# A change to a kernel

A Trainium2 kernel in Tile. Each change is traced through the code before it is run; then its result is given, and at the end why.

## The inputs

From the reference program:

~~~python
D_MODEL = 2048
BATCH = 1
SEQ = 128
DEPTH = 1
DEC_BATCH = 1
DEC_SEQ = 256
PAST_LEN = 128
GRID_W = 64
HEAD_DIM = 128
W_A = D_MODEL // 4
W_B = D_MODEL // 4
W_C = D_MODEL // 4
W_D = D_MODEL // 4
N_HEADS_A = W_A // HEAD_DIM
N_HEADS_B = W_B // HEAD_DIM
N_GROUPS_D = 4
GROUP_D = W_D // N_GROUPS_D
POOL_WINDOWS = (2, 4, 8, 16)
CHUNK_A = 64
CHUNK_B = 128
CONV_W = 3
D_FF = 5632
EPS = 1e-6
SPLIT_SIZES = (W_A,) * 5 + (W_B,) * 2 + (W_C,) * 3 + (W_D,)
D_IN = sum(SPLIT_SIZES)
SPLIT_POINTS = [int(v) for v in np.cumsum(SPLIT_SIZES)[:-1]]
kernel_name = 'hymba_style_diffusion_hgrn2_sgu_conv_pool_step'
_first_inputs = setup_inputs
_narrow_inputs = setup_inputs
~~~

The reference program's inputs, by name, type and shape:

~~~text
x_prompt: float32 [1, 128, 2048]
x_sample: float32 [1, 256, 2048]
c: float32 [1, 2048]
state_hgrn: float32 [1, 1, 2, 4, 128, 128]
c_ctx: float32 [2048]
w_ada: float32 [1, 2048, 12288]
b_ada: float32 [1, 12288]
norm_mix: float32 [1, 2048]
norm_ffn: float32 [1, 2048]
w_in: float32 [1, 2048, 5632]
lb_logits: float32 [1, 2, 512]
hgrn_norm: float32 [1, 512]
sgu_norm: float32 [1, 512]
w_sgu: float32 [1, 4, 128, 128]
b_sgu: float32 [1, 4, 128]
w_conv_c: float32 [1, 3, 512]
w_pool: float32 [1, 4, 128, 128]
pool_scale: float32 [1, 512]
w_out: float32 [1, 2048, 2048]
w_up: float32 [1, 2048, 11264]
w_conv_ffn: float32 [1, 3, 11264]
w_down: float32 [1, 5632, 2048]
norm_final: float32 [2048]
~~~

## The kernel

This version passes the check below.

~~~python
import numpy as np
import concourse.bass as bass
import concourse.tile as tile
from concourse import mybir
from concourse._compat import with_exitstack
F32 = mybir.dt.float32
F32R = mybir.dt.float32r
U8 = mybir.dt.uint8
AF = mybir.ActivationFunctionType
ALU = mybir.AluOpType
PSUM = bass.MemoryType.PSUM
P = 128
D = 2048
KD = D // P
T = 384
TP = 128
TS = 256
NG = 3
D_FF = 5632
GRID_W = 64
EPS = 1e-6
RANGES = ((0, TP, 0), (TP, T, 1))
WINDOWS = (2, 4, 8, 16)
LEVELS = (1, 2, 4, 8, 16, 32, 64)
PAD = 8
PW = PAD + TP + 2 * PAD + TS + PAD
OFF = (PAD, PAD + TP + 2 * PAD)
W_V, W_GBV, W_U, W_DX, W_CC, W_CH, W_CB, W_H0 = range(8)
N_WIN = 11
ROUNDS = ((0, 2), (2, 6), (6, 16))
ADA_PE = ((3, (0, 1)), (2, (1,)), (4, (0, 1)))
ADA_DVE = ((2, (0, 1)), (5, (0, 1, 2, 3)))
PARTS = ((0, 16), (16, 14), (30, 14))
SMALLS = (
    ("c", 32), ("norm_mix", 16), ("norm_ffn", 16), ("norm_final", 16), ("b_ada", 96),
    ("hgrn_norm", 4), ("sgu_norm", 4), ("pool_scale", 4), ("lb", 8),
    ("wcc", 12), ("wcf", 264),
)
T_DMA = 1.46
T_MM = 0.165
T_MM512 = 0.218
class Engine:
    def __init__(self, eng, pipe, key, fixed, slow, fast, quick):
        self._e, self._p, self._k = eng, pipe, key
        self._f, self._s, self._q, self._quick = fixed, slow, fast, quick
    def __getattr__(self, name):
        f = getattr(self._e, name)
        if name == "dma_start":
            return f
        rate = self._q if name in self._quick else self._s
        def call(*args, **kw):
            out = kw["out"] if "out" in kw else args[0]
            n = 1
            for d in out.shape[1:]:
                n *= d
            self._p.book(self._k, self._f + rate * n)
            return f(*args, **kw)
        return call
class Pipe:
    def __init__(self, nc, pools, look_dma, look_split, backlog):
        self.nc = nc
        self.V = Engine(nc.vector, self, "d", 0.075, 1.04e-3, 0.52e-3, ("tensor_copy", "tensor_scalar"))
        self.S = Engine(nc.scalar, self, "a", 0.14, 0.83e-3, 0.83e-3, ())
        self.pools = pools
        self.LD, self.LS = look_dma, look_split
        self.backlog = backlog
        self.chunks = []
        self.threads = []
        self.now = 0.0
        self.clock = {"d": 0.0, "a": 0.0, "q": 0.0}
        self.end = 0.0
    def add(self, **chunk):
        self.chunks.append(chunk)
    def book(self, key, cost):
        self.clock[key] = max(self.clock[key], self.now) + cost
        self.end = max(self.end, self.clock[key])
    def dma(self, c):
        raw = self.pools["raw"].tile([P, 1024], F32, tag="raw", name="raw")
        self.nc.sync.dma_start(raw, c["src"])
        c["raw"] = raw
        self.clock["q"] = max(self.clock["q"], self.now) + T_DMA
        c["there"] = self.clock["q"] + 2.0
    def split(self, c):
        if not c.get("split", True):
            return 0
        def gen():
            c["hi"] = self.pools["hi"].tile([P, 1024], F32R, tag="hi", name="whi")
            c["lo"] = self.pools["lo"].tile([P, 1024], F32R, tag="lo", name="wlo")
            self.S.copy(c["hi"], c["raw"])
            yield
            self.V.tensor_sub(c["lo"], c["raw"], c["hi"].bitcast(F32))
        c["gen"] = gen()
        self.threads.insert(sum(t[0] in self.splits for t in self.threads), [c["gen"], c["there"]])
        self.splits.append(c["gen"])
        return 1
    splits = []
    def spawn(self, gen, delay=0.0):
        self.threads.append([gen, self.clock[delay] + 0.1 if isinstance(delay, str) else self.now + delay])
    def start(self, gen):
        self.spawn(gen)
        self.step(self.threads[-1])
    def step(self, th):
        self.end = self.now
        try:
            wait = next(th[0])
        except StopIteration:
            self.threads.remove(th)
            if th[0] in self.splits:
                self.splits.remove(th[0])
            return False
        th[1] = self.clock[wait] + 0.1 if isinstance(wait, str) else max(self.end, self.now) + (wait or 0.1)
        return True
    def run_threads(self):
        for th in list(self.threads):
            own = th[0] in self.splits
            while th in self.threads and th[1] <= self.now and (own or max(self.clock["d"], self.clock["a"]) - self.now < self.backlog):
                self.step(th)
    def finish(self, gen=None):
        while True:
            left = [th for th in self.threads if gen is None or th[0] is gen]
            if not left:
                return
            for th in left:
                while self.step(th):
                    pass
    def run(self):
        n = len(self.chunks)
        nxt, ahead = 0, 0
        for i in range(-self.LD, n):
            if 0 <= i + self.LD < n:
                self.dma(self.chunks[i + self.LD])
            if i < -1:
                continue
            while nxt < min(n, max(i + 1, min(i + self.LD, n))) and ahead < self.LS + (i >= 0):
                ahead += self.split(self.chunks[nxt])
                nxt += 1
            if i < 0:
                continue
            c = self.chunks[i]
            ahead -= c.get("split", True)
            if c.get("pre"):
                c["pre"]()
            if self.now < c["there"]:
                self.now = c["there"]
                self.run_threads()
            if c.get("gen"):
                self.finish(c["gen"])
            for cost in c["mm"](c):
                self.now += cost
                self.run_threads()
            self.chunks[i] = None
@with_exitstack
def trunk(ctx, tc, a, o):
    nc = tc.nc
    const = ctx.enter_context(tc.tile_pool(name="const", bufs=1))
    wp = ctx.enter_context(tc.tile_pool(name="wp", bufs=1))
    sp = ctx.enter_context(tc.tile_pool(name="sp", bufs=20))
    hp = ctx.enter_context(tc.tile_pool(name="hp", bufs=1))
    tmp = ctx.enter_context(tc.tile_pool(name="tmp", bufs=2))
    psa = ctx.enter_context(tc.tile_pool(name="psa", bufs=5, space=PSUM))
    psm = ctx.enter_context(tc.tile_pool(name="psm", bufs=3, space=PSUM))
    class WPool:
        def __init__(self, bufs):
            self.bufs = bufs
        def tile(self, *args, **kw):
            return wp.tile(*args, bufs=self.bufs, **kw)
    pipe = Pipe(nc, {"raw": WPool(5), "hi": WPool(3), "lo": WPool(3)}, 5, 2, 2.5)
    V, S, G, PE, SY = pipe.V, pipe.S, nc.gpsimd, nc.tensor, nc.sync
    def slot(name, dtype=F32, shape=(P, 4, T)):
        return sp.tile(list(shape), dtype, tag="s", name=name)
    def row_tile(name):
        return tmp.tile([P, T], F32, name=name, tag="t", bufs=3)
    def wide(name):
        return hp.tile([P, 512], F32, name=name, tag="v2", bufs=4)
    def pair(name):
        return hp.tile([P, 2, T], F32, name=name, tag="kq", bufs=6)
    def acc(name):
        return psa.tile([P, 512], F32, tag="acc", name=name)
    def misc(name):
        return psm.tile([P, 512], F32, tag="m", name=name)
    def pe(cost, out, *args, **kw):
        PE.matmul(out, *args, **kw)
        pipe.now += cost
    n_small = sum(n for _, n in SMALLS)
    x = [slot(f"x{i}") for i in range(4)]
    sm = const.tile([P, n_small], F32, name="sm")
    posr = const.tile([P, 32], F32, name="posr")
    pos = wide("pos")
    misc_c = const.tile([P, 2 * P], F32, name="misc_c")
    def load_x(i, t, q):
        q.dma_start(t, a["xT"][i * 512:(i + 1) * 512].rearrange("(k p) t -> p k t", p=P))
    load_x(0, x[0], SY)
    SY.dma_start(posr, a["pos_r"].rearrange("p k c -> p (k c)"))
    SY.dma_start(sm, a["smalls"])
    S.dma_start(misc_c, a["misc"])
    load_x(1, x[1], SY)
    S.dma_start(pos, a["pos_c"].rearrange("p k c -> p (k c)"))
    load_x(2, x[2], SY)
    load_x(3, x[3], SY)
    ident = misc_c[:, 0:P]
    ones = misc_c[:, P:2 * P]
    one1 = misc_c[:, P:P + 1]
    at, off = {}, 0
    for name, n in SMALLS:
        at[name] = sm[:, off:off + n]
        off += n
    cvec = at["c"].rearrange("p (k v) -> p k v", v=2)
    b_ada = at["b_ada"].rearrange("p (i k) -> p i k", k=KD)
    wcc = at["wcc"].rearrange("p (m w) -> p m w", w=3)
    wcf = at["wcf"].rearrange("p (m w) -> p m w", w=3)
    eps = const.tile([P, 1], F32, name="eps")
    G.memset(eps, EPS)
    mhalf = const.tile([P, 4], F32, name="mhalf")
    G.memset(mhalf, -0.5)
    masks = const.tile([P, 8, P], U8, name="masks")
    mix = {}
    sqacc = const.tile([P, T], F32, name="sqacc")
    mods = const.tile([P, 6, KD, 2], F32, name="mods")
    def late_constants():
        for i in range(2):
            m = wide("mload")
            G.dma_start(m, a["masks"][:, 512 * i:512 * (i + 1)])
            V.tensor_copy(masks[:, 4 * i:4 * i + 4].rearrange("p l t -> p (l t)"), m)
    def mixer_weights():
        t = slot("mixw", shape=(P, 12, P))
        mix["wsT"], mix["wpl"], mix["bsg"] = t[:, 0:4], t[:, 4:8], t[:, 8:12]
        G.dma_start(mix["wsT"], a["w_sguT"].rearrange("h s p -> s h p"))
        G.dma_start(mix["wpl"], a["w_pool"].rearrange("g i o -> i g o"))
        G.dma_start(mix["bsg"], a["b_sgu"].rearrange("(o n) -> o n", o=1).to_broadcast([P, 512]).rearrange("q (h p) -> q h p", h=4))
    def mixer_state():
        mix["st0"] = slot("st0", shape=(P, 8, P))
        G.dma_start(mix["st0"], a["state"].rearrange("d h k v -> k (d h) v"))
    lb8 = at["lb"]
    lbt = const.tile([P, 4, 8], F32, name="lbt")
    V.tensor_max(lbt[:, 0], lb8, lb8)
    V.tensor_sub(lbt[:, 1], lb8, lbt[:, 0])
    S.activation(lbt[:, 2], lbt[:, 1], AF.Exp)
    V.reciprocal(lbt[:, 3], lbt[:, 2])
    V.tensor_mul(lbt[:, 2], lbt[:, 2], lbt[:, 3])
    lb = lbt[:, 0]
    V.tensor_sub(lb, lbt[:, 2], lbt[:, 2])
    omlb = lbt[:, 1]
    V.tensor_scalar(out=omlb, in0=lb, scalar1=-1.0, scalar2=1.0, op0=ALU.mult, op1=ALU.add)
    pick = const.tile([P, 64], F32, name="pick")
    G.memset(pick, 0.0)
    G.memset(pick[:, 31:32], 1.0)
    svp = const.tile([P, 64], F32, name="svp")
    V.memset(svp, 0.0)
    sv = svp[:, 0:2 * KD].rearrange("p (k v) -> p k v", v=2)
    S.activation(sv, cvec, AF.Silu)
    def mean_square_rows(ps, sq):
        for g in range(NG):
            pe(0.21, ps[:, g:g + 1], sq[:, g * P:(g + 1) * P], one1, start=True, stop=True)
    def rstd_of(ps, n, count, name):
        r = tmp.tile([P, n], F32, name=f"{name}_r")
        V.tensor_scalar(out=r, in0=ps[:, 0:n], scalar1=1.0 / count, scalar2=EPS, op0=ALU.mult, op1=ALU.add)
        q = tmp.tile([P, n], F32, name=f"{name}_q")
        G.tensor_tensor(out=q, in0=r, in1=mhalf[:, 0:n], op=ALU.pow)
        return q
    def diags(q):
        out = []
        for g in range(NG):
            dg = tmp.tile([P, P], F32, name="dg", bufs=3)
            V.tensor_scalar(out=dg, in0=ident, scalar1=q[:, g:g + 1], scalar2=None, op0=ALU.mult)
            out.append(dg)
        return out
    def broadcast_rows(dst, dgs):
        for g in range(NG):
            pe(0.22, dst[:, g * P:(g + 1) * P], ones, dgs[g], start=True, stop=True)
    bc1 = tmp.tile([P, T], F32, name="bc1", bufs=1)
    def add_pos(xt, i, pos, posr):
        lat = xt[:, :, TP:T].rearrange("p k (r c) -> p k r c", c=GRID_W)
        if i < 2:
            add = posr[:, 16 * i:16 * i + 16].rearrange("p (k c) -> p k c", c=4).unsqueeze(3).to_broadcast([P, 4, 4, GRID_W])
        else:
            add = pos[:, 256 * (i - 2):256 * (i - 1)].rearrange("p (k c) -> p k c", c=GRID_W).unsqueeze(2).to_broadcast([P, 4, 4, GRID_W])
        for k in range(4):
            V.tensor_add(lat[:, k], lat[:, k], add[:, k])
    n1 = {}
    def input_squares(i):
        add_pos(x[i], i, pos, posr)
        n1[i] = slot("sq0")
        S.activation(n1[i], x[i], AF.Square)
    def input_sums(i):
        if i == 0:
            n1["ps"] = misc("ps_n1")
        for k in range(4):
            PE.matmul(n1["ps"][:, 0:T], ones, n1[i][:, k], start=i == 0 and k == 0, stop=i == 3 and k == 3)
    def input_norm():
        v1 = row_tile("v1")
        S.activation(v1, n1["ps"][:, 0:T], AF.Sqrt, bias=eps, scale=1.0 / D)
        V.reciprocal(bc1, v1)
    def columns(ps, n, place):
        tr = tmp.tile([P, 8, 32], F32, name="tr")
        V.transpose(tr[:, 0:n].rearrange("p j c -> p (j c)"), ps[:, 0:32 * n])
        j0 = 0
        for i, k0, m in place:
            dst = mods[:, i, k0:k0 + m]
            V.tensor_add(dst, tr[:, j0:j0 + m, 0:2], b_ada[:, i, k0:k0 + m].unsqueeze(2).to_broadcast([P, m, 2]))
            if i in (1, 4):
                nm = at["norm_mix" if i == 1 else "norm_ffn"][:, k0:k0 + m]
                V.scalar_tensor_tensor(out=dst, in0=dst, scalar=1.0, in1=nm.unsqueeze(2).to_broadcast([P, m, 2]), op0=ALU.add, op1=ALU.mult)
            j0 += m
    ada_ps = {}
    def ada_pe(src, key, k0, nk, place, then=None):
        w = 256 // nk
        def mm(c):
            if k0 == 0:
                ada_ps[key] = misc("ps_ada")
            ps = ada_ps[key]
            raw = c["raw"].rearrange("p (k s n) -> p k s n", k=nk, s=4)
            for k in range(k0, k0 + nk):
                for s in range(4):
                    PE.matmul(ps[32 * s:32 * s + 32, 0:w], svp[:, 2 * k:2 * k + 32], raw[:, k - k0, s], start=k == 0, stop=k == KD - 1, tile_position=(0, 32 * s))
                yield 0.07 + w * 0.00167
            if k0 + nk == KD:
                def later():
                    columns(ada_ps.pop(key), w // 32, place)
                    yield
                    if then:
                        yield from then()
                pipe.spawn(later(), 0.2)
        return dict(src=src, mm=mm, split=False)
    def ada_mod_pe(i, halves=(0, 1)):
        return [ada_pe(a["w_ada_pe"][i - 2, h, k], (i, h), k, 1, [(i, 8 * h, 8)]) for h in halves for k in range(KD)]
    ada_acc = {}
    def ada_dve(i, q4, k2):
        def mm(c):
            raw = c["raw"].rearrange("p (k n) -> p k n", k=2)
            if k2 == 0:
                ada_acc[i, q4] = [wide("aacc0"), wide("aacc1")]
            t = ada_acc[i, q4]
            for kk in range(2):
                k = 2 * k2 + kk
                for v in range(2):
                    if k == 0:
                        V.tensor_scalar(out=t[v], in0=raw[:, kk], scalar1=sv[:, k, v:v + 1], scalar2=None, op0=ALU.mult)
                    else:
                        V.scalar_tensor_tensor(out=t[v], in0=raw[:, kk], scalar=sv[:, k, v:v + 1], in1=t[v], op0=ALU.mult, op1=ALU.add)
            if k2 == 7:
                def later():
                    ps = misc("ps_mod")
                    for v in range(2):
                        for s in range(4):
                            PE.matmul(ps[32 * s:32 * s + 32, 0:P], pick[:, 31 - v:63 - v], t[v][:, s * P:(s + 1) * P], start=v == 0, stop=v == 1, tile_position=(0, 32 * s))
                    pipe.now += 0.56
                    yield 0.4
                    columns(ps, 4, [(i, 4 * q4, 4)])
                pipe.spawn(later(), "d")
            yield 0.0
        return dict(src=a["w_ada_dve"][i - 2, q4, k2], mm=mm, split=False)
    def ada_mod_dve(i, q4s):
        return [ada_dve(i, q4, k2) for q4 in q4s for k2 in range(8)]
    def mm_a(out, wh, wl, xh, xl, first, last):
        PE.matmul(out, wh, xh, start=first, stop=False)
        PE.matmul(out, wh, xl, start=False, stop=False)
        PE.matmul(out, wl, xh, start=False, stop=last)
    def mm_b(out, xh, xl, wh, wl, first, last):
        PE.matmul(out, xh, wh, start=first, stop=False)
        PE.matmul(out, xh, wl, start=False, stop=False)
        PE.matmul(out, xl, wh, start=False, stop=last)
    def split_affine(src, hi, lo, A, B, bc):
        t = row_tile("ht")
        V.tensor_mul(t, src, bc)
        yield
        for t0, t1, v in RANGES:
            S.activation(t[:, t0:t1], t[:, t0:t1], AF.Identity, scale=A[:, v:v + 1], bias=B[:, v:v + 1])
        S.copy(hi, t)
        yield
        V.tensor_sub(lo, t, hi.bitcast(F32))
    def split_into(hi, lo, src):
        S.copy(hi, src)
        V.tensor_sub(lo, src, hi.bitcast(F32))
    hh, hl = [None] * 4, [None] * 4
    def h_slots(i, name):
        hh[i] = slot(f"{name}h{i}", F32R)
        hl[i] = slot(f"{name}l{i}", F32R)
    h_done = set()
    def h_make(j):
        if j % 4 == 0:
            h_slots(j // 4, "h")
        yield from split_affine(x[j // 4][:, j % 4], hh[j // 4][:, j % 4], hl[j // 4][:, j % 4], mods[:, 1, j], mods[:, 0, j], bc1)
        h_done.add(j)
    z = {}
    yh, yl = [None] * 4, [None] * 4
    ya = []
    def y_slots(i):
        yh[i] = slot(f"yh{i}", F32R)
        yl[i] = slot(f"yl{i}", F32R)
    def need_h(n):
        while not all(k in h_done for k in range(n)):
            for th in list(pipe.threads):
                pipe.step(th)
    def win_group(grp, rnd, evac):
        k_lo, k_hi = ROUNDS[rnd]
        token_major = grp in (W_V, W_GBV)
        n_acc, width = (NG, 512) if token_major else (4, T)
        accs = []
        out = []
        for k0 in range(k_lo, k_hi, 2):
            def pre(k0=k0):
                if rnd < 2 or grp == 0:
                    need_h(k0 + 2)
                if rnd == 2 and k0 == k_lo:
                    if grp == 0:
                        mixer_weights()
                    if grp == W_CC:
                        late_constants()
                    if grp == W_CB:
                        mixer_state()
            def mm(c, k0=k0):
                if k0 == k_lo:
                    accs.extend(acc(f"acc{m}") for m in range(n_acc))
                    if rnd == 0:
                        z[grp] = slot(f"z{grp}", shape=(P, n_acc, width))
                hi = c["hi"].rearrange("p (k n) -> p k n", k=2)
                lo = c["lo"].rearrange("p (k n) -> p k n", k=2)
                for m in range(n_acc):
                    w = slice(m * P, (m + 1) * P)
                    for kk in range(2):
                        k = k0 + kk
                        xh, xl = hh[k // 4][:, k % 4], hl[k // 4][:, k % 4]
                        if token_major:
                            mm_b(accs[m], xh[:, w], xl[:, w], hi[:, kk], lo[:, kk], k == k_lo, k == k_hi - 1)
                            yield 3 * T_MM512
                        else:
                            mm_a(accs[m][:, 0:T], hi[:, kk, w], lo[:, kk, w], xh, xl, k == k_lo, k == k_hi - 1)
                            yield 3 * T_MM
                    if k0 == k_hi - 2:
                        evac(z[grp], m, accs[m][:, 0:width])
            out.append(dict(src=a["w_in"][grp, k0 // 2], mm=mm, pre=pre))
        return out
    def ev_first(zt, m, t):
        S.copy(zt[:, m], t)
    def ev_add(zt, m, t):
        V.tensor_add(zt[:, m], t, zt[:, m])
    def ev_gbv(zt, m, t):
        ev_add(zt, m, t)
        S.activation(zt[:, m], zt[:, m], AF.Gelu_apprx_tanh)
        if m == NG - 1:
            ms = tmp.tile([P, 4], F32, name="ms")
            for g in range(NG):
                S.activation(wide("junk"), zt[:, g], AF.Square, accum_out=ms[:, g:g + 1])
            q = rstd_of(ms, NG, 512, "sg")
            for g in range(NG):
                S.activation(zt[:, g], zt[:, g], AF.Copy, scale=q[:, g:g + 1])
    def ev_u(zt, m, t):
        ev_add(zt, m, t)
        S.activation(zt[:, m], zt[:, m], AF.Gelu_apprx_tanh)
        if m == 3:
            pipe.spawn(sgu(zt), "a")
    def sgu(u):
        gb = z.pop(W_GBV)
        for h in range(4):
            ps = misc("ps_sgu")
            for g in range(NG):
                pe(0.22, ps[:, g * P:(g + 1) * P], gb[:, g, h * P:(h + 1) * P], mix["wsT"][:, h], start=True, stop=True)
            yield
            t = row_tile("sgt").rearrange("p (g t) -> p g t", g=NG)
            V.scalar_tensor_tensor(out=t, in0=ps[:, 0:T].rearrange("p (g t) -> p g t", g=NG), scalar=at["sgu_norm"][:, h:h + 1],
                                   in1=mix["bsg"][:, h].unsqueeze(1).to_broadcast([P, NG, P]), op0=ALU.mult, op1=ALU.add)
            V.tensor_mul(u[:, h], t.rearrange("p g t -> p (g t)"), u[:, h])
            yield
    def ev_dx(zt, m, t):
        ev_add(zt, m, t)
        if m == 3:
            pipe.spawn(pool(z.pop(W_DX)), "d")
    def pool(d):
        inv = slot("inv")
        G.dma_start(inv.rearrange("p m t -> p (m t)"), a["invcnt"].rearrange("(o n) -> o n", o=1).to_broadcast([P, 4 * T]))
        yield 3.0
        y_slots(3)
        for m in range(4):
            w = WINDOWS[m]
            pad = wide("padx")
            G.memset(pad[:, 0:PW], 0.0)
            for (t0, t1, v) in RANGES:
                S.copy(pad[:, OFF[v]:OFF[v] + t1 - t0], d[:, m, t0:t1])
            yield
            cur, nxt, step = pad, wide("pads"), 1
            while step < w:
                n = PW - 2 * step + 1
                V.tensor_add(nxt[:, 0:n], cur[:, 0:n], cur[:, step:step + n])
                cur, nxt, step = nxt, cur, 2 * step
                yield
            for (t0, t1, v) in RANGES:
                s0 = OFF[v] - w // 2
                V.tensor_mul(nxt[:, t0:t1], cur[:, s0:s0 + t1 - t0], inv[:, m, t0:t1])
            V.tensor_sub(d[:, m], nxt[:, 0:T], d[:, m])
            yield
            ps = misc("ps_pool")
            pe(0.65, ps[:, 0:T], mix["wpl"][:, m], d[:, m], start=True, stop=True)
            sc = at["pool_scale"][:, m:m + 1]
            S.activation(yh[3][:, m], ps[:, 0:T], AF.Identity, scale=sc)
            yield
            V.scalar_tensor_tensor(out=yl[3][:, m], in0=ps[:, 0:T], scalar=sc, in1=yh[3][:, m].bitcast(F32), op0=ALU.mult, op1=ALU.subtract)
            yield
    def conv3(dst, src, w, m):
        for (t0, t1, v) in RANGES:
            V.scalar_tensor_tensor(out=dst[:, t0 + 1:t1], in0=src[:, t0:t1 - 1], scalar=w[:, m, 0:1], in1=dst[:, t0 + 1:t1], op0=ALU.mult, op1=ALU.add)
            V.scalar_tensor_tensor(out=dst[:, t0:t1 - 1], in0=src[:, t0 + 1:t1], scalar=w[:, m, 2:3], in1=dst[:, t0:t1 - 1], op0=ALU.mult, op1=ALU.add)
    def ev_ch(zt, m, t):
        ev_add(zt, m, t)
        V.tensor_mul(z[W_CC][:, m], z[W_CC][:, m], zt[:, m])
        S.activation(zt[:, m], z[W_CC][:, m], AF.Copy, scale=wcc[:, m, 1:2])
        if m == 3:
            pipe.spawn(conv(z[W_CC], zt), "a")
    def conv(cc, yc):
        for m in range(4):
            conv3(yc[:, m], cc[:, m], wcc, m)
            yield
        z.pop(W_CC)
    def ev_cb(zt, m, t):
        ev_add(zt, m, t)
        if m == 3:
            def mul():
                yc = z[W_CH]
                for m in range(4):
                    V.tensor_mul(yc[:, m], yc[:, m], zt[:, m])
                    yield
                z.pop(W_CB)
            pipe.spawn(mul(), "d")
    def ev_head(zt, m, t, hd):
        ev_add(zt, m, t)
        if m in (1, 2):
            c = 4 * (m - 1) + hd
            S.activation(zt[:, m], zt[:, m], AF.Sigmoid)
            S.activation(zt[:, m], zt[:, m], AF.Identity, scale=omlb[:, c:c + 1], bias=lb[:, c:c + 1])
        if m == 3:
            S.activation(zt[:, m], zt[:, m], AF.Silu)
            pipe.spawn(hgrn(zt, hd), "a")
    so = o["state"]
    def hgrn(zt, hd):
        z.pop(W_H0 + hd)
        vt, st0 = z[W_V], mix["st0"]
        Q, F, B = zt[:, 0], zt[:, 1], zt[:, 2]
        wk = slot("hw")
        Vf, Vb, Uf, Ub = wk[:, 0], wk[:, 1], wk[:, 2], wk[:, 3]
        kq = pair("kq")
        KM, QM = kq[:, 0], kq[:, 1]
        S.activation(Vf, F, AF.Copy, scale=-1.0, bias=1.0)
        S.activation(Vb, B, AF.Copy, scale=-1.0, bias=1.0)
        V.tensor_mul(Uf, Q, F)
        V.tensor_mul(Ub, Q, B)
        yield
        V.tensor_add(KM, Vf, Vb)
        yield
        sc = Q.rearrange("p (g t) -> p g t", g=NG)
        def products(km, qm):
            ps = misc("ps_sc")
            for g in range(NG):
                s = slice(g * P, (g + 1) * P)
                pe(0.22, ps[:, s], km[:, s], qm[:, s], start=True, stop=True)
            return ps
        def merge(ps, lev):
            V.copy_predicated(sc, masks[:, lev].unsqueeze(1).to_broadcast([P, NG, P]), ps[:, 0:T].rearrange("p (g t) -> p g t", g=NG))
        def halves(ap, b):
            v = ap.rearrange("p (n two b) -> p n two b", two=2, b=b)
            return v[:, :, 0], v[:, :, 1]
        ps = products(KM, Q)
        yield
        merge(ps, 7)
        yield
        for lev, b in enumerate(LEVELS):
            n = T // (2 * b)
            (vf0, _), (_, vb1) = halves(Vf, b), halves(Vb, b)
            (_, uf1), (ub0, _) = halves(Uf, b), halves(Ub, b)
            (k0, k1), (q0, q1) = halves(KM, b), halves(QM, b)
            S.copy(k0, vf0)
            S.copy(k1, vb1)
            S.copy(q0, ub0)
            S.copy(q1, uf1)
            yield
            ps = products(KM, QM)
            (tf0, tf1), (tb0, tb1) = [[t[:, :, 0:1] for t in halves(y, b)] for y in (F, B)]
            V.tensor_mul(uf1, uf1, tf0.to_broadcast([P, n, b]))
            V.tensor_mul(vf0, vf0, tf1.to_broadcast([P, n, b]))
            V.tensor_mul(ub0, ub0, tb1.to_broadcast([P, n, b]))
            V.tensor_mul(vb1, vb1, tb0.to_broadcast([P, n, b]))
            V.tensor_mul(tf0, tf0, tf1)
            V.tensor_mul(tb0, tb0, tb1)
            yield
            merge(ps, lev)
            yield
        pt = misc("ps_vt")
        for i, (vv, g) in enumerate(((Vf, 0), (Vb, 0), (Vf, 1), (Vb, 2))):
            PE.transpose(pt[:, i * P:(i + 1) * P], vv[:, g * P:(g + 1) * P], ident)
        pipe.now += 0.8
        vT = wide("vT")
        S.copy(vT, pt)
        yield
        pS = misc("ps_st")
        for i, g in enumerate((0, 0, 1, 2)):
            pe(0.22, pS[:, i * P:(i + 1) * P], vT[:, i * P:(i + 1) * P], vt[:, g, hd * P:(hd + 1) * P], start=True, stop=True)
        sn = wide("sn")
        S.copy(sn[:, 0:2 * P], pS[:, 0:2 * P])
        G.dma_start(so[0:2, hd].rearrange("d k v -> k d v"), sn[:, 0:2 * P].rearrange("p (d v) -> p d v", d=2))
        yield
        for d, (tt, g) in enumerate(((F, 1), (B, 2))):
            V.scalar_tensor_tensor(out=sn[:, (2 + d) * P:(3 + d) * P], in0=st0[:, 4 * d + hd], scalar=tt[:, g * P:g * P + 1],
                                   in1=pS[:, (2 + d) * P:(3 + d) * P], op0=ALU.mult, op1=ALU.add)
        yield
        po = misc("ps_o")
        for g in range(NG):
            s = slice(g * P, (g + 1) * P)
            parts = [(vt[:, g, hd * P:(hd + 1) * P], sc[:, g])]
            if g == 1:
                parts += [(st0[:, hd], Uf[:, s]), (sn[:, 3 * P:4 * P], Ub[:, s])]
            if g == 2:
                parts += [(sn[:, 2 * P:3 * P], Uf[:, s]), (st0[:, 4 + hd], Ub[:, s])]
            for i, (l, r) in enumerate(parts):
                pe(0.22, po[:, s], l, r, start=i == 0, stop=i == len(parts) - 1)
        osb, o2 = KM, QM
        S.activation(o2, po[:, 0:T], AF.Square)
        S.copy(osb, po[:, 0:T])
        yield
        pm = misc("ps_ms")
        mean_square_rows(pm, o2)
        yield
        qn = rstd_of(pm, NG, P, "hg")
        yield 0.8
        dgs = diags(qn)
        yield
        pb = misc("ps_bc")
        broadcast_rows(pb, dgs)
        if not ya:
            ya.append(slot("ya"))
        V.tensor_mul(osb, osb, zt[:, 3])
        yield
        V.scalar_tensor_tensor(out=ya[0][:, hd], in0=osb, scalar=at["hgrn_norm"][:, hd:hd + 1], in1=pb[:, 0:T], op0=ALU.mult, op1=ALU.mult)
        yield
    def merge_streams(main, side, rate):
        due, side = 0.0, list(side)
        for c in main:
            pipe.add(**c)
            due += rate
            while due >= 1.0 and side:
                pipe.add(**side.pop(0))
                due -= 1.0
        return side
    def rounds(rnd, evac):
        return [c for g in range(N_WIN) for c in win_group(g, rnd, evac)]
    def ada_start(j2):
        def then():
            for t in h_make(2 * j2), h_make(2 * j2 + 1):
                yield from t
        return [ada_pe(a["w_ada_1"][j2, k2], (0, j2), 2 * k2, 2, [(0, 2 * j2, 2), (1, 2 * j2, 2)], then) for k2 in range(8)]
    for rnd, (k0, k1) in enumerate(ROUNDS):
        ada = [c for j2 in range(k0 // 2, k1 // 2) for c in ada_start(j2)]
        if rnd == 0:
            side = ada
        else:
            main = rounds(rnd - 1, ev_first if rnd == 1 else ev_add)
            side = merge_streams(main, ada, len(ada) / (len(main) - 1.0))
        for c in side:
            pipe.add(**c)
    evs = {W_V: ev_add, W_GBV: ev_gbv, W_U: ev_u, W_DX: ev_dx, W_CC: ev_add, W_CH: ev_ch, W_CB: ev_cb}
    last = []
    for g in range(N_WIN):
        last += win_group(g, 2, evs.get(g) or (lambda zt, m, t, hd=g - W_H0: ev_head(zt, m, t, hd)))
    side_dve = [c for i, q4s in ADA_DVE if i == 2 for c in ada_mod_dve(i, q4s)]
    side_pe = [c for i, hs in ADA_PE for c in ada_mod_pe(i, hs)]
    mixed = []
    while side_dve or side_pe:
        if side_dve:
            mixed.append(side_dve.pop(0))
        for _ in range(2):
            if side_pe:
                mixed.append(side_pe.pop(0))
    side2 = merge_streams(last, mixed, 1.2)
    x2 = [None] * 4
    def load_pos():
        P2["pos"] = wide("pos2")
        G.dma_start(P2["pos"], a["pos_c"].rearrange("p k c -> p (k c)"))
    P2 = {}
    def x_pos(i):
        add_pos(x2[i], i, P2["pos"], posr)
        yield
    def residual(t, m, gi):
        if gi == 2:
            pipe.finish(P2[m // 4])
        for t0, t1, v in RANGES:
            V.scalar_tensor_tensor(out=x2[m // 4][:, m % 4, t0:t1], in0=t[:, t0:t1], scalar=mods[:, gi, m, v:v + 1],
                                   in1=x2[m // 4][:, m % 4, t0:t1], op0=ALU.mult, op1=ALU.add)
    def squares(m):
        xt = x2[m // 4][:, m % 4]
        if m == 0:
            S.activation(sqacc, xt, AF.Square)
        else:
            sq = row_tile("sq")
            S.activation(sq, xt, AF.Square)
            V.tensor_add(sqacc, sqacc, sq)
    def split_y(i, src):
        y_slots(i)
        for m in range(4):
            split_into(yh[i][:, m], yl[i][:, m], src[:, m])
    def wout_group(q4, ks, first, last):
        accs = []
        out = []
        for n, k0 in enumerate(ks):
            def pre(n=n):
                if first and q4 == 0:
                    if n == 0:
                        split_y(2, z.pop(W_CH))
                        load_pos()
                        for i in range(4):
                            x2[i] = slot(f"xr{i}")
                            load_x(i, x2[i], G)
                            P2[i] = x_pos(i)
                            pipe.spawn(P2[i], 8.0 + 3.0 * i)
                    if n == 2:
                        split_y(1, z.pop(W_U))
                if last and q4 == 0 and n == 0:
                    pipe.finish()
                    split_y(0, ya.pop())
                    z.pop(W_V)
            def mm(c, n=n, k0=k0):
                if n == 0:
                    accs.extend(acc(f"acc{m}") for m in range(4))
                hi = c["hi"].rearrange("p (k n) -> p k n", k=2)
                lo = c["lo"].rearrange("p (k n) -> p k n", k=2)
                for m in range(4):
                    w = slice(m * P, (m + 1) * P)
                    for kk in range(2):
                        k = k0 + kk
                        mm_a(accs[m][:, 0:T], hi[:, kk, w], lo[:, kk, w], yh[k // 4][:, k % 4], yl[k // 4][:, k % 4],
                             n == 0 and kk == 0, n == len(ks) - 1 and kk == 1)
                        yield 3 * T_MM
                    if n == len(ks) - 1:
                        residual(accs[m], 4 * q4 + m, 2)
                        if last:
                            squares(4 * q4 + m)
            out.append(dict(src=a["w_out"][q4, k0 // 2], mm=mm, pre=pre))
        return out
    main = [c for q4 in range(4) for c in wout_group(q4, (12, 14, 8, 10, 4, 6), True, False)]
    side2 = merge_streams(main, side2, len(side2) / 22.0)
    for c in side2:
        pipe.add(**c)
    for q4 in range(4):
        for c in wout_group(q4, (0, 2), False, True):
            pipe.add(**c)
    gh, gl = {}, {}
    def norm_rows():
        ps = misc("ps_n2")
        mean_square_rows(ps, sqacc)
        dgs = diags(rstd_of(ps, NG, D, "n2"))
        bc = misc("ps_bc2")
        broadcast_rows(bc, dgs)
        S.copy(bc1, bc[:, 0:T])
        return bc1
    def make_h2():
        pipe.finish()
        bc = norm_rows()
        h_done.clear()
        def rest(k0):
            for k in range(k0, KD, 2):
                if hh2[k // 4] is None:
                    h_slots(k // 4, "h2")
                    hh2[k // 4] = True
                yield from split_affine(x2[k // 4][:, k % 4], hh[k // 4][:, k % 4], hl[k // 4][:, k % 4], mods[:, 4, k], mods[:, 3, k], bc)
                h_done.add(k)
        hh2 = [None] * 4
        for k0 in range(2):
            pipe.spawn(rest(k0))
    def g_slots(n):
        for i in range((n + 3) // 4):
            gh[i] = slot(f"gh{i}", F32R)
            gl[i] = slot(f"gl{i}", F32R)
    def up_group(part, i):
        b0, kb = PARTS[part][0] + 2 * i, 2 * i
        accs = []
        out = []
        for k2 in range(8):
            def pre(k2=k2):
                if k2 == 0 and i == 0:
                    if part == 0:
                        make_h2()
                    g_slots(PARTS[part][1])
                if part == 0 and i == 0:
                    need_h(min(2 * k2 + 4, KD))
            def mm(c, k2=k2):
                if k2 == 0:
                    accs.extend([acc("acc0"), None, acc("acc2"), None])
                    accs[1], accs[3] = acc("acc1"), misc("acc3")
                hi = c["hi"].rearrange("p (k n) -> p k n", k=2)
                lo = c["lo"].rearrange("p (k n) -> p k n", k=2)
                for m in (0, 2, 1, 3):
                    w = slice(m * P, (m + 1) * P)
                    for kk in range(2):
                        k = 2 * k2 + kk
                        mm_a(accs[m][:, 0:T], hi[:, kk, w], lo[:, kk, w], hh[k // 4][:, k % 4], hl[k // 4][:, k % 4], k == 0, k == KD - 1)
                        yield 3 * T_MM
                    if k2 == 7 and m >= 2:
                        pipe.start(glu(accs[m - 2][:, 0:T], accs[m][:, 0:T], b0 + m - 2, kb + m - 2))
            out.append(dict(src=a["w_up"][b0 // 2, k2], mm=mm, pre=pre))
        return out
    def glu(av, ag, blk, kb):
        p, c = pair("glu"), pair("up")
        yv, yg, cv, cg = p[:, 0], p[:, 1], c[:, 0], c[:, 1]
        S.copy(cv, av)
        S.copy(cg, ag)
        S.activation(yg, cg, AF.Copy, scale=wcf[:, 44 + blk, 1:2])
        S.activation(yv, cv, AF.Copy, scale=wcf[:, blk, 1:2])
        yield
        conv3(yg, cg, wcf, 44 + blk)
        yield
        S.activation(yg, yg, AF.Silu)
        conv3(yv, cv, wcf, blk)
        yield
        V.tensor_mul(yv, yv, yg)
        yield
        S.copy(gh[kb // 4][:, kb % 4], yv)
        yield
        V.tensor_sub(gl[kb // 4][:, kb % 4], yv, gh[kb // 4][:, kb % 4].bitcast(F32))
        yield
    def down_group(part, q4):
        b0, n = PARTS[part]
        accs = []
        out = []
        for k2 in range(n // 2):
            def pre(k2=k2):
                if q4 == 0 and k2 == n // 2 - 1:
                    pipe.finish()
            def mm(c, k2=k2):
                if k2 == 0:
                    accs.extend(acc(f"acc{m}") for m in range(4))
                hi = c["hi"].rearrange("p (k n) -> p k n", k=2)
                lo = c["lo"].rearrange("p (k n) -> p k n", k=2)
                for m in range(4):
                    w = slice(m * P, (m + 1) * P)
                    for kk in range(2):
                        k = 2 * k2 + kk
                        mm_a(accs[m][:, 0:T], hi[:, kk, w], lo[:, kk, w], gh[k // 4][:, k % 4], gl[k // 4][:, k % 4], k == 0, k == n - 1)
                        yield 3 * T_MM
                    if k2 == n // 2 - 1:
                        residual(accs[m], 4 * q4 + m, 5)
                        if part == len(PARTS) - 1:
                            squares(4 * q4 + m)
            out.append(dict(src=a["w_down"][q4, b0 // 2 + k2], mm=mm, pre=pre))
        return out
    g2 = [c for i, q4s in ADA_DVE if i == 5 for c in ada_mod_dve(i, q4s)]
    for part, (b0, n) in enumerate(PARTS):
        ups = [c for i in range(n // 2) for c in up_group(part, i)]
        if part == 0:
            for c in ups[:8]:
                pipe.add(**c)
            ups = ups[8:]
        g2 = merge_streams(ups, g2, 0.6)
        for q4 in range(4):
            for c in down_group(part, q4):
                pipe.add(**c)
    for i in range(4):
        input_squares(i)
    for i in range(3):
        input_sums(i)
    pipe.chunks[1]["pre"] = lambda: (input_sums(3), input_norm())
    pipe.run()
    pipe.finish()
    bc = norm_rows()
    for m in range(KD):
        xt = x2[m // 4][:, m % 4]
        V.scalar_tensor_tensor(out=xt, in0=xt, scalar=at["norm_final"][:, m:m + 1], in1=bc, op0=ALU.mult, op1=ALU.mult)
        if m % 2 == 1:
            SY.dma_start(o["yT"][(m - 1) * P:(m + 1) * P].rearrange("(k p) t -> p k t", p=P), x2[m // 4][:, m % 4 - 1:m % 4 + 1])
def _constants():
    f32 = np.float32
    quarter = D // 4
    freq = np.exp(-np.log(f32(10000.0)) * np.arange(quarter, dtype=f32) / f32(quarter)).astype(f32)
    r = np.arange(TS // GRID_W, dtype=f32)[None, :] * freq[:, None]
    c = np.arange(GRID_W, dtype=f32)[None, :] * freq[:, None]
    pr = np.concatenate([np.sin(r), np.cos(r)], 0).astype(f32)
    pc = np.concatenate([np.sin(c), np.cos(c)], 0).astype(f32)
    s, t = np.arange(P)[:, None], np.arange(P)[None, :]
    masks = np.zeros((P, 8, P), f32)
    for i, b in enumerate(LEVELS):
        masks[:, i] = (s // (2 * b) == t // (2 * b)) & (s // b != t // b)
    masks[:, 7] = s == t
    inv = np.zeros((4, T), f32)
    for m, w in enumerate(WINDOWS):
        for t0, t1, _ in RANGES:
            n = t1 - t0
            pos = np.arange(n)
            cnt = np.clip(pos + w // 2, 0, n) - np.clip(pos - w // 2, 0, n)
            inv[m, t0:t1] = f32(1.0) / cnt.astype(f32)
    mi = np.zeros((P, 2 * P), f32)
    mi[:, 0:P] = np.eye(P)
    mi[:, P:2 * P] = 1.0
    def tiles(v):
        return np.ascontiguousarray(v.reshape(8, P, -1).transpose(1, 0, 2))
    return {"pos_r": tiles(pr), "pos_c": tiles(pc), "masks": masks.reshape(P, 8 * P), "invcnt": inv.reshape(-1), "misc": mi}
def _chunks(w, nk, cols):
    k = w.shape[0] // P
    out = []
    for cs in cols:
        g = np.concatenate([w[:, c0:c1] for c0, c1 in cs], 1)
        out.append(g.reshape(k // nk, nk, P, -1).transpose(0, 2, 1, 3).reshape(k // nk, P, -1))
    return np.stack(out)
def _weights(i):
    def cut(n, width, base=0):
        return [[(base + c, base + c + width)] for c in range(0, n, width)]
    def strips(nk, cols, tiles):
        c = _chunks(wa, nk, cols)
        return c.reshape(*c.shape[:3], nk, tiles, 4, 32).swapaxes(4, 5).reshape(c.shape)
    wa, wi, wo, wu, wd = (np.asarray(i[n])[0] for n in ("w_ada", "w_in", "w_out", "w_up", "w_down"))
    q, v, ff, fb, g, u, gbv, cb, cc, ch, dx = (512 * n for n in range(11))
    win = [[(c, c + 512)] for c in (v, gbv, u, dx, cc, ch, cb)]
    win += [[(c + h * P, c + (h + 1) * P) for c in (q, ff, fb, g)] for h in range(4)]
    up = [[(b, b + 256), (D_FF + b, D_FF + b + 256)] for b in range(0, D_FF, 256)]
    return {
        "w_ada_1": strips(2, [[(s * D + j, s * D + j + 256) for s in range(2)] for j in range(0, D, 256)], 4),
        "w_ada_pe": np.stack([strips(1, cut(D, 1024, m * D), 8) for m in range(2, 6)]),
        "w_ada_dve": np.stack([strips(2, cut(D, 512, m * D), 4) for m in range(2, 6)]),
        "w_in": _chunks(wi, 2, win),
        "w_out": _chunks(wo, 2, cut(D, 512)),
        "w_up": _chunks(wu, 2, up),
        "w_down": _chunks(wd, 2, cut(D, 512)),
    }
def _layout(i):
    def col(v):
        v = np.asarray(v).reshape(-1)
        return v.reshape(-1, P).T
    xT = np.concatenate([np.asarray(i["x_prompt"])[0], np.asarray(i["x_sample"])[0]], 0).T
    cc = np.stack([np.asarray(i["c_ctx"]), np.asarray(i["c"])[0]], -1)
    parts = {
        "c": cc.reshape(KD, P, 2).transpose(1, 0, 2).reshape(P, 32),
        "norm_mix": col(i["norm_mix"]), "norm_ffn": col(i["norm_ffn"]), "norm_final": col(i["norm_final"]),
        "b_ada": col(i["b_ada"]), "hgrn_norm": col(i["hgrn_norm"]), "sgu_norm": col(i["sgu_norm"]),
        "pool_scale": col(i["pool_scale"]), "lb": col(i["lb_logits"]),
        "wcc": np.asarray(i["w_conv_c"])[0].reshape(3, 4, P).transpose(2, 1, 0).reshape(P, 12),
        "wcf": np.asarray(i["w_conv_ffn"])[0].reshape(3, 88, P).transpose(2, 1, 0).reshape(P, 264),
    }
    sm = np.concatenate([parts[n] for n, _ in SMALLS], 1)
    out = {
        "smalls": sm, "xT": xT,
        "state": np.asarray(i["state_hgrn"])[0, 0],
        "w_sguT": np.asarray(i["w_sgu"])[0].transpose(0, 2, 1),
        "b_sgu": np.asarray(i["b_sgu"]).reshape(-1),
        "w_pool": np.asarray(i["w_pool"])[0],
    }
    out.update(_weights(i))
    out.update(_constants())
    return {n: np.ascontiguousarray(v) for n, v in out.items()}
def kernel(**inputs):
    import concourse.bacc as bacc
    from concourse.bass_utils import run_bass_kernel_spmd
    nc = bacc.Bacc("TRN2", target_bir_lowering=False, num_devices=1)
    arrays = _layout(inputs)
    ins = {n: nc.dram_tensor(f"in_{n}", v.shape, mybir.dt.from_np(v.dtype), kind="ExternalInput").ap() for n, v in arrays.items()}
    outs = {
        "yT": nc.dram_tensor("out_yT", (D, T), F32, kind="ExternalOutput").ap(),
        "state": nc.dram_tensor("out_state", (2, 4, P, P), F32, kind="ExternalOutput").ap(),
    }
    with tile.TileContext(nc) as tc, tc.manual_schedule():
        trunk(tc, ins, outs)
    r = run_bass_kernel_spmd(nc, [{f"in_{n}": v for n, v in arrays.items()}], core_ids=[0])
    got = r.results[0]
    y = got["out_yT"].T
    st = got["out_state"]
    return (np.ascontiguousarray(y[:TP])[None], np.ascontiguousarray(y[TP:])[None], st.reshape(1, 1, 2, 4, P, P))
~~~

## The check

Each version is built for the chip and then run in the instruction-level simulator with its race detector on. The run must end, and the outputs must be finite and agree with the reference within bounds. A version can fail by a data race, a semaphore race, a deadlock, NaN or inf, wrong values, a read of memory that it has not written, or a refusal by the build. The simulator fills memory that was never written with NaN and refuses most reads of bytes that still belong to an earlier tile. Tile gives a tile its slot at its first write; tiles of one tag take their slots in the order in which the code first writes them, while other ready work may be reordered; a deadlock over slots is found when the kernel is built.

## Change 1, to the kernel above

~~~diff
--- before.py
+++ after.py
@@ -30,6 +30,8 @@
 ROUNDS = ((0, 2), (2, 6), (6, 16))
 ADA_PE = ((3, (0, 1)), (2, (1,)), (4, (0, 1)))
 ADA_DVE = ((2, (0, 1)), (5, (0, 1, 2, 3)))
+START = (((0,),), ((1,), (2,)), ((3, 4), (5, 6), (7,)))
+START_DVE = (3, 5, 7)
 PARTS = ((0, 16), (16, 14), (30, 14))
 SMALLS = (
     ("c", 32), ("norm_mix", 16), ("norm_ffn", 16), ("norm_final", 16), ("b_ada", 96),
@@ -67,7 +69,7 @@
         self.chunks = []
         self.threads = []
         self.now = 0.0
-        self.clock = {"d": 0.0, "a": 0.0, "q": 0.0}
+        self.clock = {"d": 0.0, "a": 0.0, "q": 12.0}
         self.end = 0.0
     def add(self, **chunk):
         self.chunks.append(chunk)
@@ -75,7 +77,7 @@
         self.clock[key] = max(self.clock[key], self.now) + cost
         self.end = max(self.end, self.clock[key])
     def dma(self, c):
-        raw = self.pools["raw"].tile([P, 1024], F32, tag="raw", name="raw")
+        raw = self.pools["spare" if c.get("spare") else "raw"].tile([P, 1024], F32, tag="raw", name="raw")
         self.nc.sync.dma_start(raw, c["src"])
         c["raw"] = raw
         self.clock["q"] = max(self.clock["q"], self.now) + T_DMA
@@ -125,12 +127,12 @@
                     pass
     def run(self):
         n = len(self.chunks)
-        nxt, ahead = 0, 0
-        for i in range(-self.LD, n):
-            if 0 <= i + self.LD < n:
-                self.dma(self.chunks[i + self.LD])
-            if i < -1:
-                continue
+        nxt, ahead, loaded = 0, 0, 0
+        spare = sum(bool(c.get("spare")) for c in self.chunks)
+        for i in range(-1, n):
+            while loaded < min(n, max(i + 1, spare) + self.LD):
+                self.dma(self.chunks[loaded])
+                loaded += 1
             while nxt < min(n, max(i + 1, min(i + self.LD, n))) and ahead < self.LS + (i >= 0):
                 ahead += self.split(self.chunks[nxt])
                 nxt += 1
@@ -164,7 +166,10 @@
             self.bufs = bufs
         def tile(self, *args, **kw):
             return wp.tile(*args, bufs=self.bufs, **kw)
-    pipe = Pipe(nc, {"raw": WPool(5), "hi": WPool(3), "lo": WPool(3)}, 5, 2, 2.5)
+    class Spare:
+        def tile(self, shape, dtype, tag, name):
+            return sp.tile(shape, dtype, tag="s", name=name)
+    pipe = Pipe(nc, {"spare": Spare(), "raw": WPool(5), "hi": WPool(3), "lo": WPool(3)}, 5, 2, 2.5)
     V, S, G, PE, SY = pipe.V, pipe.S, nc.gpsimd, nc.tensor, nc.sync
     def slot(name, dtype=F32, shape=(P, 4, T)):
         return sp.tile(list(shape), dtype, tag="s", name=name)
@@ -318,18 +323,20 @@
                     columns(ada_ps.pop(key), w // 32, place)
                     yield
                     if then:
-                        yield from then()
+                        then()
                 pipe.spawn(later(), 0.2)
         return dict(src=src, mm=mm, split=False)
     def ada_mod_pe(i, halves=(0, 1)):
         return [ada_pe(a["w_ada_pe"][i - 2, h, k], (i, h), k, 1, [(i, 8 * h, 8)]) for h in halves for k in range(KD)]
-    ada_acc = {}
-    def ada_dve(i, q4, k2):
+    ada_acc, pending = {}, []
+    def ada_dve(src, key, k2, place, then=None):
         def mm(c):
             raw = c["raw"].rearrange("p (k n) -> p k n", k=2)
             if k2 == 0:
-                ada_acc[i, q4] = [wide("aacc0"), wide("aacc1")]
-            t = ada_acc[i, q4]
+                while len(pending) > 1:
+                    pipe.finish(pending.pop(0))
+                ada_acc[key] = [wide("aacc0"), wide("aacc1")]
+            t = ada_acc[key]
             for kk in range(2):
                 k = 2 * k2 + kk
                 for v in range(2):
@@ -345,12 +352,16 @@
                             PE.matmul(ps[32 * s:32 * s + 32, 0:P], pick[:, 31 - v:63 - v], t[v][:, s * P:(s + 1) * P], start=v == 0, stop=v == 1, tile_position=(0, 32 * s))
                     pipe.now += 0.56
                     yield 0.4
-                    columns(ps, 4, [(i, 4 * q4, 4)])
-                pipe.spawn(later(), "d")
+                    columns(ps, 4, place)
+                    yield
+                    if then:
+                        then()
+                pending.append(later())
+                pipe.spawn(pending[-1], "d")
             yield 0.0
-        return dict(src=a["w_ada_dve"][i - 2, q4, k2], mm=mm, split=False)
+        return dict(src=src, mm=mm, split=False)
     def ada_mod_dve(i, q4s):
-        return [ada_dve(i, q4, k2) for q4 in q4s for k2 in range(8)]
+        return [ada_dve(a["w_ada_dve"][i - 2, q4, k2], (i, q4), k2, [(i, 4 * q4, 4)]) for q4 in q4s for k2 in range(8)]
     def mm_a(out, wh, wl, xh, xl, first, last):
         PE.matmul(out, wh, xh, start=first, stop=False)
         PE.matmul(out, wh, xl, start=False, stop=False)
@@ -375,7 +386,11 @@
     def h_slots(i, name):
         hh[i] = slot(f"{name}h{i}", F32R)
         hl[i] = slot(f"{name}l{i}", F32R)
-    h_done = set()
+    h_done, h_queue, h_workers = set(), [], []
+    def h_worker():
+        while h_queue:
+            yield from h_make(h_queue.pop(0))
+        h_workers.pop()
     def h_make(j):
         if j % 4 == 0:
             h_slots(j // 4, "h")
@@ -642,13 +657,18 @@
         return [c for g in range(N_WIN) for c in win_group(g, rnd, evac)]
     def ada_start(j2):
         def then():
-            for t in h_make(2 * j2), h_make(2 * j2 + 1):
-                yield from t
-        return [ada_pe(a["w_ada_1"][j2, k2], (0, j2), 2 * k2, 2, [(0, 2 * j2, 2), (1, 2 * j2, 2)], then) for k2 in range(8)]
+            h_queue.extend((2 * j2, 2 * j2 + 1))
+            for _ in range(2 - len(h_workers)):
+                h_workers.append(1)
+                pipe.spawn(h_worker())
+        place = [(0, 2 * j2, 2), (1, 2 * j2, 2)]
+        if j2 in START_DVE:
+            return [ada_dve(a["w_ada_1"][j2, k2], (0, j2), k2, place, then) for k2 in range(8)]
+        return [ada_pe(a["w_ada_1"][j2, k2], (0, j2), 2 * k2, 2, place, then) for k2 in range(8)]
     for rnd, (k0, k1) in enumerate(ROUNDS):
-        ada = [c for j2 in range(k0 // 2, k1 // 2) for c in ada_start(j2)]
+        ada = [c for j2s in START[rnd] for cs in zip(*[ada_start(j2) for j2 in j2s]) for c in cs]
         if rnd == 0:
-            side = ada
+            side = [dict(c, spare=True) for c in ada]
         else:
             main = rounds(rnd - 1, ev_first if rnd == 1 else ev_add)
             side = merge_streams(main, ada, len(ada) / (len(main) - 1.0))
@@ -683,13 +703,16 @@
             V.scalar_tensor_tensor(out=x2[m // 4][:, m % 4, t0:t1], in0=t[:, t0:t1], scalar=mods[:, gi, m, v:v + 1],
                                    in1=x2[m // 4][:, m % 4, t0:t1], op0=ALU.mult, op1=ALU.add)
     def squares(m):
-        xt = x2[m // 4][:, m % 4]
-        if m == 0:
-            S.activation(sqacc, xt, AF.Square)
-        else:
+        def gen():
+            xt = x2[m // 4][:, m % 4]
+            if m == 0:
+                S.activation(sqacc, xt, AF.Square)
+                return
             sq = row_tile("sq")
             S.activation(sq, xt, AF.Square)
+            yield
             V.tensor_add(sqacc, sqacc, sq)
+        pipe.spawn(gen(), "d")
     def split_y(i, src):
         y_slots(i)
         for m in range(4):
@@ -747,17 +770,17 @@
         bc = misc("ps_bc2")
         broadcast_rows(bc, dgs)
         S.copy(bc1, bc[:, 0:T])
-        return bc1
+        return bc, bc1
     def make_h2():
         pipe.finish()
-        bc = norm_rows()
+        bc_ps, bc = norm_rows()
         h_done.clear()
         def rest(k0):
             for k in range(k0, KD, 2):
                 if hh2[k // 4] is None:
                     h_slots(k // 4, "h2")
                     hh2[k // 4] = True
-                yield from split_affine(x2[k // 4][:, k % 4], hh[k // 4][:, k % 4], hl[k // 4][:, k % 4], mods[:, 4, k], mods[:, 3, k], bc)
+                yield from split_affine(x2[k // 4][:, k % 4], hh[k // 4][:, k % 4], hl[k // 4][:, k % 4], mods[:, 4, k], mods[:, 3, k], bc_ps[:, 0:T] if k < 2 else bc)
                 h_done.add(k)
         hh2 = [None] * 4
         for k0 in range(2):
@@ -856,10 +879,10 @@
     pipe.chunks[1]["pre"] = lambda: (input_sums(3), input_norm())
     pipe.run()
     pipe.finish()
-    bc = norm_rows()
+    bc_ps, bc = norm_rows()
     for m in range(KD):
         xt = x2[m // 4][:, m % 4]
-        V.scalar_tensor_tensor(out=xt, in0=xt, scalar=at["norm_final"][:, m:m + 1], in1=bc, op0=ALU.mult, op1=ALU.mult)
+        V.scalar_tensor_tensor(out=xt, in0=xt, scalar=at["norm_final"][:, m:m + 1], in1=bc_ps[:, 0:T] if m == 0 else bc, op0=ALU.mult, op1=ALU.mult)
         if m % 2 == 1:
             SY.dma_start(o["yT"][(m - 1) * P:(m + 1) * P].rearrange("(k p) t -> p k t", p=P), x2[m // 4][:, m % 4 - 1:m % 4 + 1])
 def _constants():
~~~

### Trace

1. The diff, in order.
- `START`, `START_DVE`: order of the first modulation groups `j2`; 3, 5 and 7 move to the vector engine.
- `clock["q"]` starts at 12.0: it affects emission order only.
- `dma`, `run`: chunks marked `spare` land in tag "s" (`sp`, 20 slots); the load loop is rewritten.
- `ada_pe`, `ada_dve`: `then()` becomes a plain call; `ada_dve` takes source, key and place; `pending` limits accumulators in tag "v2" (4 slots).
- `h_queue`, `h_worker`: two workers make the h blocks in queue order (tag "t", 3 slots; tag "s").
- `squares`: becomes a thread.
- `norm_rows`: also returns its PSUM tile, read for `k < 2` and for final `m == 0`.

2. Loads. Eight spare chunks (j2=0) come first, so at i=-1 the bound is max(0,8)+5 = 13: chunks 0-7 in "s", chunks 8-12 in the 5 raw slots. For i=0..7 the bound stays 13. At i=8 it is 14, so chunk 13 waits for chunk 8's raw slot, which only holds up the sync queue. Splits reach at most chunk i+4, already loaded. Tag "s" then holds x (4), sq0 (4) and spares (8) = 16, and a spare is 4096 bytes against the 6144-byte slot. Closed.

3. Layout of `w_ada_1` on the vector path. Do its columns match `pick` and `columns`? `strips(2, ..., 4)` gives each k 512 columns ordered (s, tile, c), as for `w_ada_dve`. `t[v][:, s*P:(s+1)*P]` is one strip, and `columns(ps, 4, place)` splits four tiles as two of modulation 0 and two of modulation 1. The order matches. `k = 2 * k2 + kk` fits nk=2.

4. Accumulators. Group 3 takes two "v2" slots and group 5 takes two. At group 7 `pending` holds two entries, so `pipe.finish(pending.pop(0))` emits group 3's matmuls before the new first write. The early `pos` tile is read out before this. Closed.

5. `squares`. Could `m=1` add before `m=0` writes `sqacc`? Start times come from `clock["d"]`, which never falls, and `run_threads` goes in list order, so `m=0` goes first. `sq` tiles use 3 "t" slots; residuals are about 1 us apart and an add is due about 0.6 us after its square, so two are usually live. `pipe.finish()` in `make_h2` and after `run` drains the rest before `sqacc` is read.

6. PSUM operands. `tensor_mul(t, src, bc_ps[:, 0:T])` and the final `scalar_tensor_tensor` each have one PSUM tensor input. The Trainium skill's PSUM page allows VectorE at most one. `S.copy(bc1, ...)` reads the same bank, and Tile orders two engines on one bank. Closed.

7. Workers: is `h_slots(i)` always called before block 4i+1..4i+3 uses it? Blocks 8 and 12 come from groups 4 and 6, each at the head of its own pair. Group 5 (10, 11) follows group 4, and group 7 (14, 15) follows group 6. A pop starts `h_make` at once, so 12 calls `h_slots(3)` before 13 starts. `need_h` steps all threads, so it ends. Names are sound.

8. Slots of "s" in that order. With (5,6) interleaved, can 12 run before 10 and 11? Round 2 merges 40 ada chunks into 22 main chunks at 40/21. After main 16, 30 are out (30.48); after main 17, 32 (32.38). Indices 30 and 31 are group 5's and group 6's last chunks, so they are adjacent, with no main chunk between.

9. Timing, with t0 at group 5's last chunk and D the vector backlog then. That chunk books 4 x 0.607 = 2.43 us, and its `later` is due at `clock["d"]` + 0.1, at least t0+2.53+D. It first emits matmuls, then `yield 0.4`, then `columns`. Group 6's matmuls take 0.57 us; its `later` is due 0.2 us after and starts directly with `columns`, once the backlog is below 2.5. If a backlog held both until one poll, group 5 would emit only its matmuls there, and group 6's `columns` would still come first. Each `then()` falls due 0.1 after its own `columns` ends on clock "d", so group 6's is due first. A poll finding both due would run group 5's first, being earlier in the list; this is the less likely case, since the gap is about 0.5 us or more.

10. So the likely queue is 12, 13, 10, 11. Group 6's `then` starts two workers. When group 5's arrives, `range(2 - len(h_workers))` is empty, so 10 and 11 wait behind 12 and 13. A worker takes 10 only after finishing 12 or 13, which includes `V.tensor_sub(lo, ...)`, the first write of `hl[3]`.

11. Live "s" tiles at that write, near main 18 to 20 of round 1:
- `z`: 11, first written in round 0 and all needed in round 2.
- x2: read by 10 and 11, still to be emitted. x3: read by 12 to 15. x0 and x1 are gone.
- `hh`, `hl` 0-2: 6. Pair 0 is still read for k=2,3 by later groups, to group 10's first chunk (main 21).

That is 11+2+6 = 19. `hh[3]` takes slot 20, and `hl[3]` would be the 21st of 20. With 10 and 11 first, x2 is freed, 18 stay live and the pair fits exactly.

12. Can a slot come free? x2 needs the `V.tensor_mul(t, src, bc)` of blocks 10 and 11, written behind the blocked `tensor_sub` on the same engine. Pair 0 needs matmuls whose `lo` weights come from vector `tensor_sub`s, also behind it. With vector work kept in written order, as `tc.manual_schedule()` suggests, the wait closes a cycle. If later ready vector work may pass, block 10 has a third "t" slot (12 and 13 hold two), x2 is freed, and the cycle opens. The printed lines do not settle which.

13. Block 8 before 6 and 7: x1-x3, z and two pairs make 18, plus 2 = 20. That fits, so only group 6 against group 5 overflows.

14. Weighing. Layout, names, PSUM operands, accumulators and `sqacc` close. What remains is `hl[3]` as the 21st tile of a 20-slot tag, waiting on x2 readers queued behind it. It rests on the estimated emission order (likely) and on in-order vector issue (plausible, not shown). The forecast is a slot deadlock found at the build, with a substantial chance that reordering or emission order avoids it.

Verdict before the run: it deadlocks (chance of passing: 46 in 100).

### Result

The version passed the check.

## Why change 1 passed

A near version deadlocked:

~~~text
DeadlockException: Deadlock detected!
Tile raw_1727 (needed by I-1728, InstDMACopy from kernel.py::80) is waiting for a slot of tag 'raw' (without tag= or offset=, a tile's tag is its name) of pool 'wp' (bufs=5); all of that tag's slots are held by raw_1641, raw_1647, raw_1681, raw_1687, raw_1693.
Tile aacc0_1729 (needed by I-1731, InstTensorScalarPtr from kernel.py::58) is waiting for a slot of tag 'v2' of pool 'hp' (bufs=4); all of that tag's slots are held by aacc0_1320, aacc0_1546, aacc1_1321, aacc1_1547.
If the tiles on a line above must be live at the same time, raise bufs= for their tag or give some of them another tag.
[cut]
~~~

From that version to this one (the hunks that bear on the fault; 2 others are left out):

~~~diff
--- before.py
+++ after.py
@@ -31,5 +31,6 @@
 ADA_PE = ((3, (0, 1)), (2, (1,)), (4, (0, 1)))
 ADA_DVE = ((2, (0, 1)), (5, (0, 1, 2, 3)))
-START_DVE = (3, 5, 6, 7)
+START = (((0,),), ((1,), (2,)), ((3, 4), (5, 6), (7,)))
+START_DVE = (3, 5, 7)
 PARTS = ((0, 16), (16, 14), (30, 14))
 SMALLS = (
@@ -328,9 +329,11 @@
     def ada_mod_pe(i, halves=(0, 1)):
         return [ada_pe(a["w_ada_pe"][i - 2, h, k], (i, h), k, 1, [(i, 8 * h, 8)]) for h in halves for k in range(KD)]
-    ada_acc = {}
+    ada_acc, pending = {}, []
     def ada_dve(src, key, k2, place, then=None):
         def mm(c):
             raw = c["raw"].rearrange("p (k n) -> p k n", k=2)
             if k2 == 0:
+                while len(pending) > 1:
+                    pipe.finish(pending.pop(0))
                 ada_acc[key] = [wide("aacc0"), wide("aacc1")]
             t = ada_acc[key]
@@ -354,5 +357,6 @@
                     if then:
                         then()
-                pipe.spawn(later(), "d")
+                pending.append(later())
+                pipe.spawn(pending[-1], "d")
             yield 0.0
         return dict(src=src, mm=mm, split=False)
@@ -657,5 +667,5 @@
         return [ada_pe(a["w_ada_1"][j2, k2], (0, j2), 2 * k2, 2, place, then) for k2 in range(8)]
     for rnd, (k0, k1) in enumerate(ROUNDS):
-        ada = [c for j2 in range(k0 // 2, k1 // 2) for c in ada_start(j2)]
+        ada = [c for j2s in START[rnd] for cs in zip(*[ada_start(j2) for j2 in j2s]) for c in cs]
         if rnd == 0:
             side = [dict(c, spare=True) for c in ada]
~~~

The easiest place to break was tag "v2", with `bufs=4`. Each vector-engine modulation group holds two tiles, `aacc0` and `aacc1`, until the matmuls in its `later()` read them. Those matmuls are not emitted when the last chunk ends. `later()` is spawned at "d" and `run_threads` can withhold it while `max(self.clock["d"], self.clock["a"]) - self.now < self.backlog` is false.

The near version's message shows the result: `aacc0_1729` waits at I-1731 while `aacc0_1320`, `aacc1_1321`, `aacc0_1546` and `aacc1_1547` hold all four slots. The groups are not named. The tile numbers 1320, 1546 and 1729 lie 226 and 183 apart, which fits three consecutive groups, so with `START_DVE = (3, 5, 6, 7)` taken in order they are likely 5, 6 and 7; between 3 and 5 stand the eight chunks of group 4. The full "raw" tag is likely a consequence, since blocked vector work reads raw chunks.

The passing version appends each `later()` to `pending`, and before a new pair runs `while len(pending) > 1: pipe.finish(pending.pop(0))`. At group 7, `pending` is [3, 5]. Group 3's matmuls are then written before the new first write, so at most two pairs contend. Taking 6 out of `START_DVE` also spaces the accumulators.

The message prints that the slots were held; that a tile keeps its slot until its last reader is Tile's release rule, which the check does not spell out.

On a chip. No chip run of this version is shown, and a pass in the simulator leaves that open.

The trace in hindsight. Step 4 reached the line that protects the accumulators. The forecast went wrong in steps 9 to 12.

The count in step 11 stands: 11 + 2 + 6 = 19, so `hl[3]` would be the 21st tile if blocks 12 and 13 came before 10 and 11. Step 10 took that order from estimated clocks, though step 9 admits that one poll finding both `then()` calls due runs group 5's first. `if self.now < c["there"]: self.now = c["there"]` can make such a coarse jump, and step 9 did not follow it.

Step 12 called reordering unsettled and leaned on `tc.manual_schedule()`. The check says that tiles of one tag take their slots in the order in which the code first writes them, "while other ready work may be reordered". But `tc.manual_schedule()` here makes every engine issue its instructions in the written order, so block 10's `V.tensor_mul(t, src, bc)` could not pass the waiting `tensor_sub`, even with the third "t" slot. In the near version too, the withheld matmuls of a finished accumulator pair were not moved ahead of the waiting first write, and the build found a deadlock. Step 11 also placed the write of `hl[3]` near main 18 to 20 by estimate; `self.backlog` can hold the workers back past main 21, after which pair 0 is no longer read. The pass does not show whether emission order or a later write kept the slots sufficient.

To carry over. When accumulators are read by a deferred generator, check that the read is written before the first write that needs their slots again. Do not rest a slot deadlock on an estimated emission order, and do not count on reordering to open a cycle.
